# A change to a kernel

A Trainium2 kernel in Tile. Each change is traced through the code before it is run; then its result is given, and at the end why.

## The inputs

From the reference program:

~~~python
D_MODEL = 1024
BATCH = 1
SEQ = 1024
DEPTH = 1
DEC_BATCH = 8
DEC_SEQ = 1
PAST_LEN = 2048
PAGE_SIZE = 128
HEAD_DIM = 64
HEADS_PER_GROUP = 4
GROUPS = ((128, 1), (512, 4), (2048, 16))
N_GROUPS = len(GROUPS)
N_HEADS = HEADS_PER_GROUP * N_GROUPS
ATTN_WIDTH = N_HEADS * HEAD_DIM
ATTN_OUT_WIDTH = HEADS_PER_GROUP * HEAD_DIM
ROT_DIM = HEAD_DIM // 4
ROPE_THETA = 500000.0
C_CONV = D_MODEL
CONV_WIDTH = 31
D_FF = 2816
FFN_CONV_WIDTH = 3
EPS = 1e-6
NEG = -1e30
IN_WIDTH = 2 * C_CONV + 3 * ATTN_WIDTH + 2 * D_MODEL
SPLITS = (C_CONV, 2 * C_CONV, 2 * C_CONV + ATTN_WIDTH, 2 * C_CONV + 2 * ATTN_WIDTH,
          2 * C_CONV + 3 * ATTN_WIDTH, 2 * C_CONV + 3 * ATTN_WIDTH + D_MODEL)
kernel_name = 'hybrid_conformer_conv_dilated_swa_convffn_step'
_drawn_inputs = setup_inputs
def setup_inputs(seed: int = 0) -> dict:
    key = jax.random.key(seed)
    ks = iter(jax.random.split(key, 32))
    def nrm(shape, scale):
        return scale * jax.random.normal(next(ks), shape, jnp.float32)
    L = DEPTH
    w0, w1, w2 = GROUPS[0][0], GROUPS[1][0], GROUPS[2][0]
    kvs = lambda w: (L, DEC_BATCH, min(w, PAST_LEN), HEADS_PER_GROUP, HEAD_DIM)
    return {
        'x_prompt': nrm((BATCH, SEQ, D_MODEL), 1.0),
        'x_sample': nrm((DEC_BATCH, DEC_SEQ, D_MODEL), 1.0),
        'state_conv': nrm((L, DEC_BATCH, CONV_WIDTH - 1, C_CONV), 0.5),
        'cache_k_w128': nrm(kvs(w0), 1.0),
        'cache_v_w128': nrm(kvs(w0), 1.0),
        'cache_k_w512': nrm(kvs(w1), 1.0),
        'cache_v_w512': nrm(kvs(w1), 1.0),
        'cache_k_w2048': nrm(kvs(w2), 1.0),
        'cache_v_w2048': nrm(kvs(w2), 1.0),
        'state_ffn_conv': nrm((L, DEC_BATCH, FFN_CONV_WIDTH - 1, 2 * D_FF), 1.0),
        'g_mix': 1.0 + nrm((L, D_MODEL), 0.05),
        'w_in': nrm((L, D_MODEL, IN_WIDTH), D_MODEL ** -0.5),
        'w_dw': nrm((L, CONV_WIDTH, C_CONV), CONV_WIDTH ** -0.5),
        'b_dw': nrm((L, C_CONV), 0.02),
        'ln_g': 1.0 + nrm((L, C_CONV), 0.05),
        'ln_b': nrm((L, C_CONV), 0.02),
        'w_conv_out': nrm((L, C_CONV, D_MODEL), C_CONV ** -0.5),
        'w_attn_out': nrm((L, ATTN_OUT_WIDTH, D_MODEL), ATTN_OUT_WIDTH ** -0.5),
        'w_out': nrm((L, D_MODEL, D_MODEL), D_MODEL ** -0.5),
        'g_ffn': 1.0 + nrm((L, D_MODEL), 0.05),
        'w_up': nrm((L, D_MODEL, 2 * D_FF), D_MODEL ** -0.5),
        'w_fdw': nrm((L, FFN_CONV_WIDTH, 2 * D_FF), FFN_CONV_WIDTH ** -0.5),
        'b_fdw': nrm((L, 2 * D_FF), 0.02),
        'w_down': nrm((L, D_FF, D_MODEL), D_FF ** -0.5),
        'g_final': 1.0 + nrm((D_MODEL,), 0.05),
    }
def setup_inputs(seed=0):
    import zlib
    import numpy as np
    out = dict(_drawn_inputs(seed))
    spreads = {}
    factors = {'b_dw': 4.141, 'ln_g': 2.758, 'ln_b': 8.0, 'b_fdw': 4.031}
    for name, (base, spread) in spreads.items():
        noise = np.random.default_rng([zlib.crc32(name.encode()), seed]).standard_normal(out[name].shape)
        drawn = base * np.exp(spread * noise) if base else spread * noise
        out[name] = __import__('jax').numpy.asarray(drawn.astype(out[name].dtype))
    for name, factor in factors.items():
        out[name] = (out[name] * factor).astype(out[name].dtype)
    return out
~~~

## The kernel

This version passes the check below. Parts that the changes do not touch are left out, as marked.

~~~python
from collections import deque
from contextlib import ExitStack
import numpy as np
import concourse.bass as bass
import concourse.tile as tile
from concourse import mybir
from concourse._compat import with_exitstack
F32 = mybir.dt.float32
F32R = mybir.dt.float32r
AF = mybir.ActivationFunctionType
ALU = mybir.AluOpType
AX = mybir.AxisListType
P = 128
# ... lines 14 to 17 left out
NC3 = 3
CW = T // NC3
KB = DM // P
DFF = 2816
NPAIR = DFF // P
# ... lines 23 to 32 left out
EARLY = 300
GAPS = (4, 3, 2)
LAG = 1
PACE = 3
POOLK = (0, 1, 2, 3)
TURNS = ((0, 0, 0, 1, 1, 1), (2, 2, 2, 2, 2, 3))
LD = 9
RATES = (2.6, 2)
R5 = 2.5
RA = (2.5, 2.5, 3, 3)
OMAJOR = 2
B_RATE = 1
# ... lines 45 to 51 stand in the diff
class Queue:
    def __init__(self, engine, tie):
        self.engine, self.tie, self.held, self.last = engine, tie, False, None
    def __getattr__(self, name):
        op = getattr(self.engine, name)
        def issue(*args, **kwargs):
            ins = op(*args, **kwargs)
            if self.held:
                self.tie(self.last, ins)
                self.last = ins
            return ins
        return issue
@with_exitstack
def trunk_step(ctx: ExitStack, tc: tile.TileContext, A: dict):
    nc = tc.nc
    PS = bass.MemoryType.PSUM
    DR = bass.MemoryType.DRAM
    const = ctx.enter_context(tc.tile_pool(name="const", bufs=1))
    wp = ctx.enter_context(tc.tile_pool(name="wp", bufs=2))
    blk = ctx.enter_context(tc.tile_pool(name="blk", bufs=NSLOT))
    small = ctx.enter_context(tc.tile_pool(name="small", bufs=2))
    dram = ctx.enter_context(tc.tile_pool(name="dram", bufs=1, space=DR))
    psb = [tc.alloc_tile_pool(name="psa", bufs=1, space=PS)]
    ph = [tc.alloc_tile_pool(name="ph0", bufs=2)]
    def scratch(name, tag, w=4 * P):
        return ph[0].tile([P, w], F32, tag=tag, name=name)
# ... lines 78 to 80 left out
    def bank(name, tag="mm"):
        return psb[0].tile([P, 512], F32, tag=tag, name=name, bufs=psn[0][tag])
    def two_banks(name):
        return psb[0].tile([P, 2, 512], F32, tag="s", name=name, bufs=1)
    def wide(name):
        return psb[0].tile([P, NC3, 512], F32, tag="wide", name=name, bufs=2)
    def half_wide(name):
        return psb[0].tile([P, 512], F32, tag="wide", name=name, bufs=2)
    def v3(ap):
        return ap.rearrange("p (a b) -> p a b", a=NC3)
    later, second, third, taps = deque(), deque(), deque(), deque()
# ... lines 92 to 101 left out
    def pump():
        for _ in range(1 + len(later) // LD):
            advance(later)
        for _ in range(B_RATE):
            advance(second)
# ... lines 107 to 112 left out
    def drain():
        while later or second or third or taps:
# ... lines 115 to 123 left out
    pace = [PACE]
    anchor = [None]
    def after(first, then):
        if first is not None:
            tc.add_manual_dep(
                then.ins, first.ins.name,
# ... lines 130 to 132 left out
    def ready(first, then):
        tc.add_manual_dep(
            then.ins, first.ins.name,
            mybir.DependencyInfo(mybir.DependencyClass.Sync, mybir.DependencyReason.DATA),
            reason="together",
        )
# ... lines 139 to 142 left out
    def fetch_w(src, name):
        n = src.shape[-1]
        raw = wp.tile([P, 1024], F32, tag="raw", name=f"raw_{name}")[:, :n]
        return raw, nc.sync.dma_start(raw, src)
    def w_tiles(name):
        return [wp.tile([P, 1024], F32R, tag=n, name=f"{n}_{name}", bufs=WB) for n in ("hi", "lo")]
    def split_w(raw, name, extra=False):
        if extra:
            hi, lo = (slot(f"{n}_{name}", F32R, 1024) for n in ("hi", "lo"))
        else:
            hi, lo = (t[:, :raw.shape[-1]] for t in w_tiles(name))
# ... lines 154 to 159 stand in the diff
        w = split_w(raw, name, extra)
        paced(d)
        return w
    def paced(d):
        n_weights[0] += 1
        if n_weights[0] % pace[0] == 0 and cache_jobs:
            dst, s = cache_jobs.pop(0)
            after(d, nc.sync.dma_start(dst, s))
    def product(ps, w, off, xh, xl, c, ks=None, late=False, behind=None):
        n = len(xh)
        sl = cs(c) if isinstance(c, int) else c
        m = sl.stop - sl.start
        ks = ks or range(n)
        passes = [(k, i) for k in ks for i in range(3)]
        if late:
            passes = [(k, i) for k in ks for i in range(2)] + [(k, 2) for k in ks]
        for k, i in passes:
            wk = w[i // 2][:, (off + k) * P:(off + k + 1) * P]
            xk = (xl if i == 1 else xh)[k][:, sl]
            ins = nc.tensor.matmul(ps[:, :m], wk, xk, start=(k == 0 and i == 0), stop=(k == n - 1 and i == 2))
            after(behind, ins)
        return ins
    def mm_blocks(jobs, xh, xl):
        for c in range(NC3):
            for w, off, name, evac in jobs:
                ps = bank(f"{name}_{c}")
                product(ps, w, off, xh, xl, c)
                evac(c, ps[:, :CW])
                pump()
    def mm_wide(jobs, xh, xl, order):
        tiles = [wide(name) for _, _, name, _ in jobs]
        for j, c in order:
            w, off, _, evac = jobs[j]
            product(tiles[j][:, c, :], w, off, xh, xl, c)
            if c == NC3 - 1:
                evac(tiles[j][:, :, :CW])
    ONE = ((0, 0), (0, 1), (0, 2))
    def split(src, hi, lo):
        act.activation(hi, src, AF.Copy)
        dve.tensor_tensor(out=lo, in0=src, in1=hi.bitcast(F32), op=ALU.subtract)
# ... lines 200 to 210 left out
        ps = bank(f"tm_{name}", "t")
# ... lines 212 to 214 left out
    def group_starts(*groups):
        return [c * CW + off for c in groups for off in TOFF]
    def rsqrt(ps, tmp):
        y, r, u = tmp
        act.activation(y, ps, AF.Sqrt, bias=eps_col)
        dve.reciprocal(r, y)
        dve.scalar_tensor_tensor(u, r, -0.5, r, ALU.mult, ALU.mult)
        dve.scalar_tensor_tensor(y, ps, EPS, u, ALU.add, ALU.mult)
        dve.scalar_tensor_tensor(r, y, 1.5, r, ALU.add, ALU.mult)
# ... lines 224 to 227 left out
    def spread(r, name, behind=None, n=CW, d=None, tag="s"):
        offs = offsets(n)
        m = len(offs)
        d = (scratch(f"diag_{name}", "sm", m * P) if d is None else d).rearrange("p (a b) -> p a b", a=m)
        dve.tensor_tensor(
# ... lines 233 to 235 left out
            op=ALU.mult,
        )
        ps = bank(f"sp_{name}", tag)
        for j, off in enumerate(offs):
            after(behind, nc.tensor.matmul(ps[:, off:off + P], onesm, d[:, j, :], start=True, stop=True))
        return ps[:, :n]
    def add_square(s, x, sl, first, name):
# ... lines 243 to 261 left out
    w_in = A["w_in"]
# ... lines 263 to 270 left out
    hh = [slot(f"hh{k}", F32R) for k in range(KB)]
    hl = [slot(f"hl{k}", F32R) for k in range(KB)]
    first_w, x_rows = [], []
    def load_rows(c):
        for off in TOFF:
# ... lines 276 to 306 left out
    def first_rows(c):
        for i in range(3 * c, 3 * c + 3):
            sq = scratch(f"sq_n1{i}", "ca", T)
            act.activation(sq[:, :DM], x_rows[i], AF.Square, scale=DM ** -0.5, accum_out=x_sum[:, i:i + 1])
        ps = spread(token_rstd(x_sum[:, 3 * c:3 * c + 3], f"n1{c}"), f"n1{c}", end[c])
        return lambda: act.activation(rows1[:, cs(c)], ps, AF.Copy)
    def first_evac(blocks, c):
        for i in blocks:
            dve.tensor_tensor(out=first_out[i][:, cs(c)], in0=pss[c, i][:, :CW], in1=rows1[:, cs(c)], op=ALU.mult)
    def rescale(c):
        rms_rows(xs, c, rows1[:, cs(c)], G_MIX, hh, hl, "n1")
    R1, R2 = (0, 1, 2), (3, 4)
    hold(True)
    hi0 = wp.tile([P, 1024], F32R, tag="hi", name="hi_ag0", bufs=WB)
    lo0 = wp.tile([P, 1024], F32R, tag="lo", name="lo_ag0", bufs=WB)
    act.activation(hi0[:, PARTS[0]], raw0[:, PARTS[0]], AF.Copy)
# ... lines 323 to 325 left out
    dve.tensor_tensor(out=lo0, in0=raw0, in1=hi0.bitcast(F32), op=ALU.subtract)
    ws = [(hi0, lo0), split_w(first_w[0], "al0"), split_w(first_w[1], "ag1")]
# ... lines 328 to 344 left out
    ws += [split_w(first_w[2], "al1"), split_w(first_w[3], "ag2")]
# ... lines 346 to 349 left out
    anchor[0] = dve.tensor_tensor(out=first_out[1], in0=first_out[1], in1=first_out[0], op=ALU.mult)
    hold(False)
    for c in range(NC3):
# ... lines 353 to 355 left out
    nc.vector.tensor_tensor(out=first_out[3], in0=first_out[3], in1=first_out[2], op=ALU.mult)
# ... lines 357 to 363 left out
    def history():
        for i in range(2):
# ... lines 366 to 368 left out
            for k in range(4):
                nc.vector.tensor_tensor(out=t[:, k], in0=t[:, k],
                                        in1=wdw[:, 4 * i + k, 0:30].unsqueeze(1).broadcast_to([P, NS, 30]), op=ALU.mult)
                if k % 2:
                    yield
            nc.vector.tensor_reduce(out=hsum[:, 4 * i:4 * i + 4, :], in_=t, op=ALU.add, axis=AX.X)
            yield
    def rows_copy(dst, src, b0, b1, lead, part=(0, 1)):
        s = src[b0:b1, lead:].rearrange("b (p f) -> p b f", p=P)
        d = dst[b0:b1].rearrange("b (p f) -> p b f", p=P)
        n = s.shape[-1] // part[1]
        f = slice(part[0] * n, (part[0] + 1) * n)
        return d[:, :, f], s[:, :, f]
    for w in WINS:
        step, parts = {128: (8, 1), 512: (2, 1), 2048: (1, 2)}[w]
        for kv in "kv":
            for b in range(0, NS, step):
                for part in range(parts):
                    cache_jobs.append(rows_copy(A[f"o_{kv}{w}"], A[f"cache_{kv}{w}"], b, b + step, 256, (part, parts)))
    cache_jobs.append(rows_copy(A["o_convs"], A["state_conv"], 0, NS, DM))
    cache_jobs.append(rows_copy(A["o_ffns"], A["state_ffn"], 0, NS, 2 * DFF))
    u_dram = [dram.tile([P, T], F32, name=f"u_dram{k}") for k in range(KB)]
# ... lines 391 to 397 stand in the diff
        def ev_gate(c, ps):
            nc.scalar.activation(sg[:, cs(c)], ps, AF.Sigmoid)
        def ev_lin(c, ps):
            anchor[0] = nc.vector.tensor_tensor(out=u[:, cs(c)], in0=ps, in1=sg[:, cs(c)], op=ALU.mult)
        def store():
            nc.gpsimd.dma_start(u_dram[j], u)
            nc.gpsimd.dma_start(A["o_u"][j], u[:, SEQ - 30:T])
        return ev_gate, ev_lin, store
    def conv_wide(j):
# ... lines 407 to 410 left out
        nc.gpsimd.tensor_scalar(acc[:, :SEQ], u[:, :SEQ], w[:, 30:31], pv[:, B_DW, j:j + 1], ALU.mult, ALU.add)
        yield
        for d in range(1, 31):
            after(anchor[0], nc.vector.scalar_tensor_tensor(
                acc[:, d:SEQ], u[:, :SEQ - d], w[:, 30 - d:31 - d], acc[:, d:SEQ], ALU.mult, ALU.add))
            yield
        r = small.tile([P, NS], F32, tag="hr", name=f"hr{j}")
        nc.vector.scalar_tensor_tensor(r, u[:, SEQ:T], w[:, 30:31], hsum[:, j, :], ALU.mult, ALU.add)
        nc.vector.tensor_scalar(acc[:, SEQ:T], r, pv[:, B_DW, j:j + 1], None, ALU.add)
        if j == 0:
            nc.scalar.activation(c_sum, acc, AF.Copy)
        else:
            nc.vector.tensor_tensor(out=c_sum, in0=c_sum, in1=acc, op=ALU.add)
        nc.gpsimd.dma_start(c_dram[j], acc)
    glus = [glu(0, *first_out[:2]), glu(1, *first_out[2:4]), glu(2, first_out[4])]
    for j in range(KB):
        if j > 2:
            glus.append(glu(j))
# ... lines 429 to 431 left out
        if j == 0:
            taps.append(history())
            rate[0] = RATES[0]
        glus[j][2]()
        taps.append(conv_wide(j))
# ... lines 437 to 444 left out
    def rope(t, g, name):
        p = slot(f"{name}p")
        nc.vector.stream_shuffle(p, t, [i ^ 8 for i in range(32)])
        nc.vector.tensor_tensor(out=t, in0=t, in1=rope_c, op=ALU.mult)
        nc.vector.tensor_tensor(out=p, in0=p, in1=rope_s, op=ALU.mult)
        if g == 0:
            nc.vector.tensor_tensor(out=t, in0=t, in1=p, op=ALU.add)
            return t
        r = slot(f"{name}r")
        nc.vector.tensor_tensor(out=major(r, g), in0=perm(t, g), in1=perm(p, g), op=ALU.add)
        nc.vector.tensor_tensor(out=r[:, SEQ:T], in0=t[:, SEQ:T], in1=p[:, SEQ:T], op=ALU.add)
        return r
    def copy_to(t, scale):
        def ev(c, ps):
            nc.scalar.activation(t[:, cs(c)], ps, AF.Copy, scale=scale)
        return ev
# ... lines 461 to 472 left out
    def attention_unit(g, p):
# ... lines 474 to 489 left out
        ot = slot(f"ot{b}", F32, 8 * OW).rearrange("p (i c) -> p i c", c=OW)
        def values():
            ps = two_banks(f"vtr{b}")
            for i in range(8):
                nc.tensor.transpose(ps[:, i // 4, i % 4 * P:(i % 4 + 1) * P], vt[:, i * P:(i + 1) * P], ident)
            nc.scalar.activation(v, ps.rearrange("p h (i c) -> p (h i) c", c=P), AF.Copy)
# ... lines 496 to 503 stand in the diff
            mx = ot[:, i, 2 * HALF:2 * HALF + 2]
            den = ot[:, i, 2 * HALF + 2:2 * HALF + 4]
            sps = two_banks(f"s{b}{i}")
            for h in range(2):
                hs = slice(h * HALF, (h + 1) * HALF)
                after(run[0], nc.tensor.matmul(sps[:, h, :nk], q[hs, i * P:(i + 1) * P], k[hs, k0:k0 + nk],
                                               start=True, stop=True))
            for products in extra:
                products(sps[:2 * NS, 0, 2 * P:3 * P + 1])
            extra.clear()
            for h in range(2):
                nc.vector.tensor_tensor_reduce(
# ... lines 516 to 558 stand in the diff
            elif g == 1:
                nc.gpsimd.dma_start(
                    o_dram[g][p].rearrange("(b j r) c -> j r b c", j=P, r=4),
                    ot.rearrange("p (r b) c -> p r b c", b=2))
            else:
                dst = o_dram[g][p].rearrange("(m t a) c -> a m t c", m=HALF, a=2)
                for a in range(2):
                    nc.gpsimd.dma_start(dst[a], ot[a * HALF:(a + 1) * HALF])
        def sample_scores():
# ... lines 568 to 570 left out
            qb = small.tile([P, 2 * NS * (NS + 1)], F32, tag="qb", name=f"qb{b}", bufs=1)
            nc.gpsimd.memset(qb, 0.0)
            qv = qb[:, :NS * (2 * NS + 1)].rearrange("p (b x) -> p b x", x=2 * NS + 1)
            for h in range(2):
                hs = slice(h * HALF, (h + 1) * HALF)
                nc.vector.tensor_copy(qv[hs, :, h * NS:h * NS + 1], q[hs, SEQ:T].unsqueeze(2))
            def products(sps):
                for i in range(NS):
                    nc.tensor.matmul(sps, qb[:, i * 2 * NS:(i + 1) * 2 * NS], kc[:, i, :],
                                     start=(i == 0), stop=(i == NS - 1))
                sc = small.tile([2 * NS, P + 1], F32, tag="sc", name=f"sc{b}", bufs=1)
# ... lines 582 to 594 stand in the diff
        oT_l = slot(f"oTl{p}", F32R)
        oh.append(oT_h)
        ol.append(oT_l)
        parts = []
        for g in range(3):
            o2 = slot(f"o2{g}{p}", F32, 8 * OW).rearrange("p (i c) -> p i c", c=OW)
            nc.gpsimd.dma_start(o2, o_dram[g][p].rearrange("(i t) c -> t i c", t=P))
            parts.append(o2)
# ... lines 603 to 606 left out
        st = small.tile([P, 8, 8, 2], F32, tag="cmb", name=f"cmb{p}", bufs=1)
        mxs = [o[:, :, 2 * HALF:2 * HALF + 2] for o in parts]
        dens = [o[:, :, 2 * HALF + 2:2 * HALF + 4] for o in parts]
        m, f, den, t = st[:, 0], [st[:, 1 + g] for g in range(3)], st[:, 4], st[:, 5]
        after(anchor[0], nc.vector.tensor_tensor(out=m, in0=mxs[0], in1=mxs[1], op=ALU.max))
        nc.vector.tensor_tensor(out=m, in0=m, in1=mxs[2], op=ALU.max)
        for g in range(3):
            nc.vector.tensor_tensor(out=f[g], in0=mxs[g], in1=m, op=ALU.subtract)
# ... lines 615 to 619 left out
        nc.vector.tensor_tensor(out=den, in0=f[0], in1=dens[0], op=ALU.mult)
        for g in (1, 2):
            nc.vector.tensor_tensor(out=t, in0=f[g], in1=dens[g], op=ALU.mult)
            nc.vector.tensor_tensor(out=den, in0=den, in1=t, op=ALU.add)
# ... lines 624 to 626 left out
        for g in range(3):
            nc.vector.tensor_tensor(out=f[g], in0=f[g], in1=den, op=ALU.mult)
            o = parts[g][:, :, :2 * HALF].rearrange("p i (h d) -> p i h d", h=2)
            nc.vector.tensor_tensor(out=o, in0=o, in1=f[g].unsqueeze(3).broadcast_to([P, 8, 2, HALF]), op=ALU.mult)
            os_.append(parts[g][:, :, :2 * HALF])
            yield
        nc.vector.tensor_tensor(out=os_[0], in0=os_[0], in1=os_[1], op=ALU.add)
        nc.vector.tensor_tensor(out=os_[0], in0=os_[0], in1=os_[2], op=ALU.add)
        nc.vector.reciprocal(sst[:, 2:3], sst[:, 1:2])
        nc.vector.tensor_scalar(ssp, ssp, sst[:, 2:3], None, ALU.mult)
# ... lines 637 to 640 left out
        ps = two_banks(f"otr{p}")
# ... lines 642 to 645 left out
        third.append(sample_out(p))
    def sample_out(p):
# ... lines 648 to 650 left out
        for g in range(3):
# ... lines 652 to 654 left out
            for h in range(2):
                nc.gpsimd.dma_start(pb[h * HALF:(h + 1) * HALF], pp_dram[p][h, g].partition_broadcast(HALF))
            yield
            for i in range(NS):
                nc.vector.tensor_tensor_reduce(
                    out=pb[:, i, :], in0=pb[:, i, :], in1=vc[:, i, :], scale=1.0, scalar=0.0,
                    op0=ALU.mult, op1=ALU.add, accum_out=acc[:, g, i:i + 1])
            yield
        nc.vector.tensor_tensor(out=acc[:, 3], in0=acc[:, 0], in1=acc[:, 1], op=ALU.add)
        nc.vector.tensor_tensor(out=acc[:, 3], in0=acc[:, 3], in1=acc[:, 2], op=ALU.add)
        split(acc[:, 3], oh[p][:, SEQ:T], ol[p][:, SEQ:T])
    c_norm = []
    def layer_norm():
# ... lines 668 to 670 left out
        for c in ALL:
            ps = bank(f"lm{c}", "sto"[c])
            nc.tensor.matmul(ps[:, :CW], onesm, c_sum[:, cs(c)], start=True, stop=True)
            nc.scalar.activation(mub[:, cs(c)], ps[:, :CW], AF.Copy, scale=1.0 / DM)
        yield
        vs = scratch("vs", "ln", T)
        for k in range(KB):
            d = slot(f"cn{k}")
            c_norm.append(d)
            nc.gpsimd.dma_start(d, c_dram[k])
            nc.vector.tensor_tensor(out=d, in0=d, in1=mub, op=ALU.subtract)
# ... lines 682 to 690 left out
        for c in ALL:
            nc.scalar.activation(rb[:, cs(c)], spread(rl[:, 3 * c:3 * c + 3], f"lv{c}", tag="sto"[c]), AF.Copy)
        yield
        for k in range(KB):
            d = c_norm[k]
            nc.vector.tensor_tensor(out=d, in0=d, in1=rb, op=ALU.mult)
            if k % 2:
                yield
    rate[0] = RATES[1]
# ... lines 700 to 707 stand in the diff
    sb_dram = [dram.tile([P, T], F32, name=f"sb_dram{k}") for k in range(KB)]
    last_sig = [None]
    def sig_to(t):
        def ev(c, ps):
            last_sig[0] = nc.scalar.activation(t[:, cs(c)], ps, AF.Sigmoid)
        return ev
    def times(t):
        def ev(c, ps):
            nc.vector.tensor_tensor(out=t[:, cs(c)], in0=ps, in1=t[:, cs(c)], op=ALU.mult)
        return ev
# ... lines 718 to 733 left out
    def swish(k):
        d = c_norm[k]
        after(last_sig[0], nc.scalar.activation(d, d, AF.Silu, scale=pv[:, LN_G, k:k + 1], bias=pv[:, LN_B, k:k + 1]))
        sh.append(slot(f"sh{k}", F32R))
        last_sig[0] = nc.scalar.activation(sh[k], d, AF.Copy)
    def rest(k):
        sl_.append(slot(f"sl{k}", F32R))
        nc.vector.tensor_tensor(out=sl_[k], in0=c_norm[k], in1=sh[k].bitcast(F32), op=ALU.subtract)
    order = (6, 7, 4, 5, 0, 1, 2, 3)
    wat = {}
    for i in range(-2, KB):
# ... lines 745 to 752 left out
        if jj not in wat:
            wat[jj] = load_w(A["w_attn"][:, jj * 1024:(jj + 1) * 1024], f"wat{jj}")
        mm_blocks([(wat[jj], (j % 4) * 2, f"ob{j}", times(sbs[j]))], oh, ol)
# ... lines 756 to 761 left out
    ph[0].release()
    ph[0] = tc.alloc_tile_pool(name="ph1", bufs=1)
    mh, ml = [], []
    for j in range(KB):
# ... lines 766 to 770 left out
        a, b = slot(f"mh{j}", F32R), slot(f"ml{j}", F32R)
        def merge(sl, sa=sa, mb=mb, a=a, b=b):
            nc.vector.tensor_tensor(out=mb[:, sl], in0=mb[:, sl], in1=sa[:, sl], op=ALU.add)
            split(mb[:, sl], a[:, sl], b[:, sl])
        def gate(c, ps, ev=times(sa), merge=merge):
            ev(c, ps)
            merge(cs(c))
        last_one = j == KB - 1
        mm_blocks([(load_w(A["w_conv_out"][j], f"wco{j}"), 0, f"oa{j}", gate if last_one else times(sa))], sh, sl_)
        if not last_one:
            merge(slice(0, T))
        mh.append(a)
        ml.append(b)
# ... lines 784 to 790 left out
    for r in range(2):
        nc.vector.tensor_tensor(out=fst[:, :, r, :], in0=fst[:, :, r, :],
                                in1=wfd[:, :, r:r + 1].broadcast_to(shp), op=ALU.mult)
    nc.vector.tensor_tensor(out=fpre, in0=fst[:, :, 0, :], in1=fst[:, :, 1, :], op=ALU.add)
    nc.vector.tensor_tensor(out=fpre, in0=fpre, in1=bfd.unsqueeze(2).broadcast_to(shp), op=ALU.add)
    psb[0].release()
    psn[0] = PSB
    psb[0] = tc.alloc_tile_pool(name="psc", bufs=1, space=PS, reuse_waits="tile")
# ... lines 799 to 801 left out
    def add_to(t):
        def ev(ps):
            nc.vector.tensor_tensor(out=v3(t), in0=ps, in1=v3(t), op=ALU.add)
        return ev
    s2 = slot("s2")
    def out_job(j):
        nc.sync.dma_start(x1[j], x_in[j])
        return load_w(A["w_out"][j], f"wo{j}"), 0, f"xo{j}", add_to(x1[j])
    END = range(KB - 3, KB)
    for j in range(KB - 3):
        mm_wide([out_job(j)], mh, ml, ONE)
        nc.gpsimd.dma_start(x1_dram[j], x1[j])
        for c in ALL:
            add_square(s2, x1[j], cs(c), j == 0, f"n2{j}{c}")
    last = [out_job(j) for j in END]
# ... lines 817 to 838 stand in the diff
        nc.scalar.activation(acc, z, AF.Identity, scale=wfd[:, o, 2:3], bias=bfd[:, o:o + 1])
        for d, r in ((1, 1), (2, 0)):
            b = acc[:, d:SEQ]
            nc.vector.scalar_tensor_tensor(b, z[:, :SEQ - d], wfd[:, o, r:r + 1], b, ALU.mult, ALU.add)
        nc.vector.scalar_tensor_tensor(acc[:, SEQ:], z[:, SEQ:], wfd[:, o, 2:3], fpre[:, o, :], ALU.mult, ALU.add)
        nc.vector.tensor_copy(zt[:, o, :], z[:, SEQ - 2:])
        return acc
    def gated(j, ga, va):
        nc.scalar.activation(ga, ga, AF.Silu)
        nc.vector.tensor_tensor(out=va, in0=va, in1=ga, op=ALU.mult)
        nc.gpsimd.dma_start(g_dram[j], va)
    plain = [(0, "ug0"), (NPAIR, "uv0"), (1, "ug1"), (NPAIR + 1, "uv1")]
    ws = [w_first] + [load_w(A["w_up"][i], plain[i][1]) for i in (1, 2)]
    zs = [big(f"{name}z") for _, name in plain]
# ... lines 853 to 859 stand in the diff
    t5 = [slot(f"t5f{i}") for i in range(2)]
    T2, T7, T4 = [], [], []
    with tc.high_priority(2 * EARLY):
        for i in range(4):
            b11, b12 = half(x1[i], 0), half(x1[i], 1)
            b21, b22 = half(x1[i + 4], 0), half(x1[i + 4], 1)
            f7, f2, f4 = (ph[0].tile([P, HT], F32, tag=n, name=f"{n}t{i}") for n in ("s1", "s2", "s4"))
            nc.vector.tensor_tensor(out=f7, in0=b22, in1=b12, op=ALU.subtract)
            nc.vector.scalar_tensor_tensor(f2, f7, -1.0, b11, ALU.mult, ALU.subtract)
            nc.vector.scalar_tensor_tensor(f4, f2, -1.0, b21, ALU.mult, ALU.subtract)
            nc.vector.tensor_tensor(out=half(t5[i // 2], i % 2), in0=b11, in1=b12, op=ALU.subtract)
            for f, to, n in ((f2, T2, "t2"), (f7, T7, "t7"), (f4, T4, "t4")):
                t = slot(f"{n}{i}", F32R)
                split(f, half(t, 0), half(t, 1))
                to.append(t)
    def ev_plain(ps):
        nc.scalar.activation(v3(zs[3]), ps, AF.Copy)
    mm_wide([(load_w(A["w_up"][3], "uv1"), 0, "uv1", ev_plain)], h2h, h2l, ONE)
    for i in range(4):
        split(half(t5[i // 2], i % 2), half(h2h[i], 1), half(h2l[i], 1))
# ... lines 880 to 883 left out
    B11 = [half(h2h[i], 0) for i in range(4)], [half(h2l[i], 0) for i in range(4)]
    B21 = [half(h2h[i + 4], 0) for i in range(4)], [half(h2l[i + 4], 0) for i in range(4)]
    B22 = [half(h2h[i + 4], 1) for i in range(4)], [half(h2l[i + 4], 1) for i in range(4)]
    T5 = [half(h2h[i], 1) for i in range(4)], [half(h2l[i], 1) for i in range(4)]
    T2, T7, T4 = rows_of(T2), rows_of(T7), rows_of(T4)
    psb[0].release()
    psb[0] = tc.alloc_tile_pool(name="psu", bufs=1, space=PS, reuse_waits="tile")
    def pair_weights(j):
        src = A["w_ups"][j - PLAIN]
        sa = ph[0].tile([P, 1024], F32, tag="sa", name=f"sa{j}")
        paced(nc.sync.dma_start(sa, src[:, 512:1536]))
        nc.gpsimd.dma_start(sa, src[:, 1024:], accum_op=ALU.add)
        ra, d = fetch_w(src[:, :1024], f"ra{j}")
        w1 = split_w(ra, f"ra{j}")
        paced(d)
        sb = ph[0].tile([P, 1024], F32, tag="sb", name=f"sb{j}")
        w2, w3 = w_tiles(f"wb{j}"), w_tiles(f"wc{j}")
        s3, s1, s4, s2 = sa[:, :512], sa[:, 512:], sb[:, :512], sb[:, 512:]
        with tc.high_priority(EARLY):
            nc.vector.tensor_tensor(out=s2, in0=s1, in1=ra[:, 512:], op=ALU.add)
            nc.vector.tensor_tensor(out=s4, in0=s2, in1=ra[:, :512], op=ALU.add)
            for (hi, lo), parts in ((w2, (s1, s2)), (w3, (s4, s3))):
                for n, x in enumerate(parts):
# ... lines 907 to 917 stand in the diff
            for k in range(4):
                for i in range(3):
                    wk = w[i // 2][:, (off + k) * P:(off + k + 1) * P]
                    xk = (xl if i == 1 else xh)[k][:, s * SUB:(s + 1) * SUB]
                    nc.tensor.matmul(ps[:, s, :SUB], wk, xk, start=(first and k == 0 and i == 0),
                                     stop=(k == 3 and i == 2), skip_group_check=True)
    gh, gl = [None] * NPAIR, [None] * NPAIR
    def load_g(j):
# ... lines 926 to 928 left out
        gl[j] = slot(f"gl{j}", F32R) if j < CHUNKS[0][1] else ph[0].tile([P, T], F32R, tag="gl", name=f"gl{j}", bufs=7)
        split(g, gh[j], gl[j])
    def strassen_pair(j):
        w1, w2, w3, w4 = pair_weights(j)
        a, b, c = (psb[0].tile([P, 2, 512], F32, tag="q", name=f"q{n}{j}", bufs=4) for n in "abc")
        pa, pb, pc = (t[:, :, :SUB] for t in (a, b, c))
        s1, s2, s4 = (ph[0].tile([P, HT], F32, tag=n, name=f"{n}_{j}") for n in ("s1", "s2", "s4"))
        zg, zv = big(f"ug{j}z"), big(f"uv{j}z")
        first, last = j == PLAIN, j == NPAIR - 1
        c11, c12, c21, c22 = v2(half(zg, 0)), v2(half(zg, 1)), v2(half(zv, 0)), v2(half(zv, 1))
        def q3(new):
            strassen_product(c, w3, 0, B22, new)
        def q5():
            strassen_product(c, w2, 0, T5, True)
            nc.scalar.activation(v2(s4), pc, AF.Copy)
        def q7():
            strassen_product(b, w3, 4, T7, False)
            if last:
                nc.scalar.activation(c22, pb, AF.Copy, scale=-1.0)
            else:
                nc.vector.scalar_tensor_tensor(c22, pb, -1.0, v2(s4), ALU.mult, ALU.subtract)
        def q4():
            strassen_product(b, w4, 0, T4, False)
            nc.scalar.activation(c21, pb, AF.Copy, scale=-1.0)
        strassen_product(b, w1, 4, B11, True)
        nc.scalar.activation(v2(s1), pb, AF.Copy)
        strassen_product(a, w1, 0, B21, True)
        nc.vector.tensor_tensor(out=c11, in0=pa, in1=v2(s1), op=ALU.add)
        if first:
            q3(True)
            nc.scalar.activation(c12, pc, AF.Copy)
            c = psb[0].tile([P, 2, 512], F32, tag="q", name=f"qd{j}", bufs=4)
            pc = c[:, :, :SUB]
        strassen_product(b, w2, 4, T2, False)
        nc.scalar.activation(v2(s2), pb, AF.Copy)
        if first:
            nc.vector.tensor_tensor(out=c12, in0=c12, in1=v2(s2), op=ALU.add)
            strassen_product(c, w2, 0, T5, True)
            nc.scalar.activation(v2(s4), pc, AF.Copy)
            nc.vector.tensor_tensor(out=c12, in0=c12, in1=v2(s4), op=ALU.add)
            q7()
            q4()
        elif last:
            q7()
# ... lines 973 to 982 stand in the diff
            q3(False)
            nc.vector.tensor_tensor(out=c12, in0=pc, in1=v2(s2), op=ALU.add)
            q4()
        if first:
            plain_conv(0)
            plain_conv(1)
        ga = narrow_conv(j, zg, slot(f"ug{j}c"))
        va = narrow_conv(NPAIR + j, zv, slot(f"uv{j}c"))
        gated(j, ga, va)
    def v2(ap):
        return ap.rearrange("p (a b) -> p a b", a=2)
    for j in range(PLAIN, NPAIR):
        if j == NPAIR - 2:
            pace[0] = 1000
        strassen_pair(j)
    nc.gpsimd.dma_start(A["o_zt"], zt)
    psb[0].release()
    psb[0] = ctx.enter_context(tc.tile_pool(name="psd", bufs=1, space=PS, reuse_waits="tile"))
    ph[0].release()
    ph[0] = ctx.enter_context(tc.tile_pool(name="ph2", bufs=2, reuse_waits="tile"))
    x1 = [None] * KB
    def load_x1(o):
        if o < KB and x1[o] is None:
            x1[o] = slot(f"xs{o}")
            nc.sync.dma_start(x1[o], x1_dram[o])
    def down_jobs(ci):
        a, b = CHUNKS[ci]
        nk = b - a
        per = max(1, 8 // nk)
        for oo in range(KB // per):
            n = per * nk * P
            w = load_w(A["w_down"][:, a * DM + oo * n:a * DM + oo * n + n], f"wd{ci}{oo}")
            for o in range(oo * per, oo * per + per):
                load_x1(o)
                yield w, (o % per) * nk, f"dn{ci}{o}", add_to(x1[o])
                load_x1(o + 1)
    def down(ci):
        a, b = CHUNKS[ci]
        nxt = deque(range(*CHUNKS[ci + 1]))
        for i, job in enumerate(down_jobs(ci)):
# ... lines 1023 to 1029 stand in the diff
    a, b = CHUNKS[-1]
    jobs = list(down_jobs(len(CHUNKS) - 1))
    first, tiles = jobs[:2], [wide(f"dn_{i}") for i in range(2)]
    for ks in (range(b - a - 1), (b - a - 1,)):
        for i, (w, off, _, _) in enumerate(first):
            for c in ALL:
                product(tiles[i][:, c, :], w, off, gh[a:b], gl[a:b], c, ks)
    for o in range(OMAJOR):
        if o < 2:
            jobs[o][3](tiles[o][:, :, :CW])
        else:
            mm_wide([jobs[o]], gh[a:b], gl[a:b], ONE)
# ... lines 1042 to 1047 left out
    def last_block(o, c, ps):
        w, off, _, _ = jobs[o]
        sl = tokens(c)
        product(ps, w, off, gh[a:b], gl[a:b], sl)
        xk = x1[o][:, sl]
        evac = nc.vector.tensor_tensor(out=xk, in0=ps[:, :sl.stop - sl.start], in1=xk, op=ALU.add)
        q = s3q[:, :sl.stop - sl.start]
        nc.scalar.activation(q, xk, AF.Square)
        nc.vector.tensor_tensor(out=s3[:, sl], in0=s3[:, sl], in1=q, op=ALU.add)
        for _ in range(min(len(todo), TURNS[c - 1][o - OMAJOR])):
            todo.popleft()(evac)
    def last_rows(c, k, behind):
        xk = x1[k][:, tokens(c)]
        if k in POOLK:
            nc.scalar.activation(xk, xk, AF.Copy, scale=pv[:, G_FIN, k:k + 1])
            nc.gpsimd.tensor_tensor(out=xk, in0=xk, in1=rows2[:, tokens(c)], op=ALU.mult)
        else:
            after(behind, nc.vector.scalar_tensor_tensor(
                xk, xk, pv[:, G_FIN, k:k + 1], rows2[:, tokens(c)], ALU.mult, ALU.mult))
# ... lines 1067 to 1070 left out
    for c in range(LAST):
# ... lines 1072 to 1076 left out
        nc.scalar.activation(rows2[:, tokens(c)], rps, AF.Copy)
        todo.extend(lambda behind, c=c, k=k: last_rows(c, k, behind) for k in range(KB))
    turned, yg = [], {}
    t0, n = FIN[LAST][0], FIN[LAST][1] - FIN[LAST][0]
    def scale_out(o):
        yg[o] = slot(f"yg{o}", F32, n)
        nc.scalar.activation(yg[o], x1[o][:, tokens(LAST)], AF.Copy, scale=pv[:, G_FIN, o:o + 1])
    def turn_out(o):
        for i, off in enumerate(offsets(n)):
            nc.tensor.transpose(turned[o // 4][:, i, o % 4 * P:(o % 4 + 1) * P], yg[o][:, off:off + P], ident)
    for o in range(OMAJOR):
        scale_out(o)
    for o in range(OMAJOR, KB):
# ... lines 1090 to 1092 left out
        if o == KB - 2:
            turned = [wide("turned0"), wide("turned1")]
# ... lines 1095 to 1100 left out
    for i, off in enumerate(offs):
        skip = max(offs[i - 1] + P - off, 0) if i else 0
        for h in range(2):
            y = slot(f"y{i}{h}", F32, 512)
            ps = turned[h][:, i, :]
            if h:
                nc.scalar.activation(y, ps, AF.Copy, scale=r[:, i:i + 1])
            else:
                nc.vector.tensor_scalar(y, ps, r[:, i:i + 1], None, ALU.mult)
            nc.sync.dma_start(A["o_yt"][off + skip:off + P, h * 512:h * 512 + 512], y[skip:])
# ... lines 1111 to 1149 left out
def _layout(i):
# ... lines 1151 to 1165 left out
    a["w_in"] = _tiles(i["w_in"][0])
# ... lines 1167 to 1173 left out
    wd = i["w_down"][0].reshape(NPAIR, P, KB, P)
# ... lines 1175 to 1210 left out
def kernel(**inputs):
# ... lines 1212 to 1216 left out
    for name, a in arrays.items():
        args[name] = nc.dram_tensor(name, a.shape, mybir.dt.from_np(a.dtype), kind="ExternalInput").ap()
    for name, shape in _OUTS.items():
        args[name] = nc.dram_tensor(name, shape, F32, kind="ExternalOutput").ap()
# ... lines 1221 to 1224 left out
~~~

## The check

Each version is built for the chip and then run in the instruction-level simulator with its race detector on. The run must end, and the outputs must be finite and agree with the reference within bounds. A version can fail by a data race, a semaphore race, a deadlock, NaN or inf, wrong values, a read of memory that it has not written, or a refusal by the build. The simulator fills memory that was never written with NaN and refuses most reads of bytes that still belong to an earlier tile. Tile gives a tile its slot at its first write; tiles of one tag take their slots in the order in which the code first writes them, while other ready work may be reordered; a deadlock over slots is found when the kernel is built.

## Change 1, to the kernel above

~~~diff
--- before.py
+++ after.py
@@ -45,7 +45,7 @@
 FIN = ((0, 440), (440, 776), (776, T))
 HALF = 64
 OW = 2 * HALF + 4
-CHUNKS = ((0, 4), (4, 11), (11, 18), (18, 22))
+CHUNKS = ((0, 2), (2, 6), (6, 12), (12, 18), (18, 22))
 HT = T // 2
 SUB = HT // 2
 PLAIN = 2
@@ -154,6 +154,15 @@
         with tc.high_priority(EARLY):
             act.activation(hi, raw, AF.Copy)
             dve.tensor_tensor(out=lo, in0=raw, in1=hi.bitcast(F32), op=ALU.subtract)
+        return hi, lo
+    def load_by_dma(src, name):
+        raw, d = fetch_w(src, name)
+        hi, lo = w_tiles(name)
+        with tc.high_priority(EARLY):
+            act.activation(hi, raw, AF.Copy)
+            act.activation(lo, raw, AF.Copy, scale=-1.0)
+            nc.gpsimd.dma_start(lo, src, accum_op=ALU.add)
+        paced(d)
         return hi, lo
     def load_w(src, name, extra=False):
         raw, d = fetch_w(src, name)
@@ -391,7 +400,7 @@
     c_sum = scratch("c_sum", "ln", T)
     c_dram = [dram.tile([P, T], F32, name=f"c_dram{k}") for k in range(KB)]
     def in_jobs(*jobs):
-        mm_blocks([(load_w(w_in[o], name), 0, name, ev) for o, name, ev in jobs], hh, hl)
+        mm_blocks([(load_by_dma(w_in[o], name), 0, name, ev) for o, name, ev in jobs], hh, hl)
     def glu(j, sg=None, u=None):
         sg = sg or slot(f"sg{j}")
         u = u or slot(f"u{j}")
@@ -496,8 +505,8 @@
         def keys(i):
             prev = (g == 0 and i > 0) or (g == 1 and i % 2 == 1)
             return (2 * P if prev else P), ((i - 1) * P if prev else i * P), prev
-        probs, turned, exps, extra, run = {}, {}, {}, [], [None]
-        def scores(i):
+        probs, turned, exps = {}, {}, {}
+        def scores(i, run, extra):
             nk, k0, prev = keys(i)
             mask = mask_d if g == 2 else (mask_b if prev else mask_b[:, P:])
             sm = scratch(f"sm{b}{i}", "sm").rearrange("p (h k) -> p h k", h=2)
@@ -516,43 +525,37 @@
                     out=sm[:, h, :nk], in0=sps[:, h, :nk], in1=mask, scale=1.0, scalar=-3e38,
                     op0=ALU.add, op1=ALU.max, accum_out=mx[:, h:h + 1])
             nm = small.tile([P, 2], F32, tag="nm", name=f"nm{b}{i}")
-            anchor[0] = nc.vector.tensor_scalar(nm, mx, -1.0, None, ALU.mult)
+            anchor[0] = free[0] = nc.vector.tensor_scalar(nm, mx, -1.0, None, ALU.mult)
             probs[i] = scratch(f"pr{b}{i}", "pr").rearrange("p (h k) -> p h k", h=2)
             for h in range(2):
                 exps[i] = nc.scalar.activation(probs[i][:, h, :nk], sm[:, h, :nk], AF.Exp, bias=nm[:, h:h + 1],
                                                accum_out=den[:, h:h + 1])
-        def turn(i):
+        def turn(i, run, gate):
             nk = keys(i)[0]
             tps = bank(f"pt{b}{i}", "t")
             for h in range(2):
                 for kb in range(nk // P):
                     o = h * nk + kb * P
                     ins = nc.tensor.transpose(tps[:, o:o + P], probs[i][:, h, kb * P:(kb + 1) * P], ident)
-                    ready(exps[i], ins)
+                    for first in gate:
+                        ready(first, ins)
                     after(run[0], ins)
             run[0] = ins
             turned[i] = scratch(f"pk{b}{i}", "pk")
             nc.scalar.activation(turned[i][:, :2 * nk], tps[:, :2 * nk], AF.Copy)
-        def weigh(i):
+        def weigh(i, run, gate):
             nk, k0, _ = keys(i)
             ops = bank(f"o{b}{i}", "o")
             for h in range(2):
                 for kb in range(nk // P):
                     o = h * nk + kb * P
-                    ins = nc.tensor.matmul(ops[:, h * HALF:(h + 1) * HALF], turned[i][:, o:o + P],
-                                           v[:, k0 // P + kb, h * HALF:(h + 1) * HALF],
-                                           start=(kb == 0), stop=(kb == nk // P - 1))
-                    if i + 1 in exps:
-                        ready(exps[i + 1], ins)
-                    run[0] = ins
+                    run[0] = nc.tensor.matmul(ops[:, h * HALF:(h + 1) * HALF], turned[i][:, o:o + P],
+                                              v[:, k0 // P + kb, h * HALF:(h + 1) * HALF],
+                                              start=(kb == 0), stop=(kb == nk // P - 1))
+                    for ins in gate:
+                        ready(ins, run[0])
             nc.scalar.activation(ot[:, i, :2 * HALF], ops[:, :2 * HALF], AF.Copy)
-        def step(t):
-            if 0 <= t - 2:
-                weigh(t - 2)
-            if 0 <= t - 1 < 8:
-                turn(t - 1)
-            if t < 8:
-                scores(t)
+        parts = {"scores": scores, "turn": turn, "weigh": weigh, "exps": exps}
         def store():
             if g == 0:
                 nc.gpsimd.dma_start(o_dram[g][p].rearrange("(i t) c -> t i c", t=P), ot)
@@ -582,13 +585,35 @@
                 nc.vector.tensor_copy(sc, sps)
                 nc.gpsimd.dma_start(ss_dram[p][:, g, :], sc)
             return products
-        later.extend([lambda: None] * (3 if b == 0 else 0))
+        later.extend([lambda: None] * (3 if not units else 0))
         later.append(values)
-        for t in range(10):
-            later.append(lambda t=t: step(t))
-            if t == 1:
+        units.append((parts, store))
+        for i in range(8):
+            later.append(lambda n=8 * len(units) - 8 + i: step(n))
+            if i == 1:
                 later.append(lambda: later.insert(3, lambda products=sample_scores(): extra.append(products)))
-        later.append(store)
+    units, extra, free = [], [], [None]
+    STEPS = 6 * 8
+    def step(n):
+        run, gate = [None], []
+        part = lambda m: (units[m // 8][0], m % 8)
+        if 0 <= n - 2 < STEPS:
+            u, i = part(n - 2)
+            gate = [u["exps"][i], free[0]]
+        if 0 <= n - 3:
+            u, i = part(n - 3)
+            u["weigh"](i, run, gate)
+            if i == 7:
+                b = (n - 3) // 8
+                units[b][1]()
+                if b >= 4:
+                    second.append(combine(b - 4))
+        if 0 <= n - 2 < STEPS:
+            u, i = part(n - 2)
+            u["turn"](i, run, gate)
+        if n < STEPS:
+            u, i = part(n)
+            u["scores"](i, run, extra)
     oh, ol = [], []
     def combine(p):
         oT_h = slot(f"oTh{p}", F32R)
@@ -700,8 +725,8 @@
     for p, g in ((0, 0), (1, 0), (0, 1), (1, 1), (0, 2), (1, 2)):
         rate[0] = R5 if (p, g) == (1, 2) else RATES[1]
         attention_unit(g, p)
-        if g == 2:
-            later.append(lambda p=p: second.append(combine(p)))
+    for n in range(STEPS, STEPS + 3):
+        later.append(lambda n=n: step(n))
     later.append(lambda: second.append(layer_norm()))
     sa_dram = [dram.tile([P, T], F32, name=f"sa_dram{k}") for k in range(KB)]
     mb_dram = [dram.tile([P, T], F32, name=f"mb_dram{k}") for k in range(KB)]
@@ -817,22 +842,30 @@
     w_first = load_w(A["w_up"][0], "ug0", True)
     h2h, h2l = mh, ml
     rows2 = slot("rows2")
-    for c in range(NC3):
+    last_xo = [None]
+    def residual(c):
         ps = wide(f"xo_{c}")
         for i, j in enumerate(END):
             w, off, _, _ = last[i]
-            last_xo = product(ps[:, i, :], w, off, mh, ml, c)
+            last_xo[0] = product(ps[:, i, :], w, off, mh, ml, c)
             nc.vector.tensor_tensor(out=x1[j][:, cs(c)], in0=ps[:, i, :CW], in1=x1[j][:, cs(c)], op=ALU.add)
             nc.gpsimd.dma_start(x1_dram[j][:, cs(c)], x1[j][:, cs(c)])
             add_square(s2, x1[j], cs(c), False, f"n2{j}{c}")
         r = token_rstd(token_mean(s2, group_starts(c), f"n2{c}"), f"n2{c}")
         nc.scalar.activation(rows2[:, cs(c)], spread(r, f"n2{c}"), AF.Copy)
+    def normed(c):
         for k in range(KB + 1):
             if k < KB:
                 xk = x1[k][:, cs(c)]
                 nc.vector.scalar_tensor_tensor(xk, xk, pv[:, G_FFN, k:k + 1], rows2[:, cs(c)], ALU.mult, ALU.mult)
             if k:
                 split(x1[k - 1][:, cs(c)], h2h[k - 1][:, cs(c)], h2l[k - 1][:, cs(c)])
+    residual(0)
+    residual(1)
+    normed(0)
+    residual(2)
+    normed(1)
+    normed(2)
     def big(name):
         return ph[0].tile([P, T], F32, tag="z", name=name, bufs=ZB)
     def narrow_conv(o, z, acc):
@@ -853,7 +886,7 @@
     for c in range(NC3):
         ps = wide(f"up_{c}")
         for i in range(3):
-            product(ps[:, i, :], ws[i], 0, h2h, h2l, c, behind=last_xo)
+            product(ps[:, i, :], ws[i], 0, h2h, h2l, c, behind=last_xo[0])
             nc.scalar.activation(zs[i][:, cs(c)], ps[:, i, :CW], AF.Copy)
     def half(t, n):
         return t[:, n * HT:(n + 1) * HT]
@@ -907,11 +940,9 @@
                     a, b = hi[:, n * 512:n * 512 + 512], lo[:, n * 512:n * 512 + 512]
                     nc.scalar.activation(a, x, AF.Copy)
                     nc.vector.tensor_tensor(out=b, in0=x, in1=a.bitcast(F32), op=ALU.subtract)
-        w4 = [t[:, :512] for t in w_tiles(f"wd{j}")]
-        nc.gpsimd.dma_start(w4[0], src[:, 1536:])
-        nc.scalar.activation(w4[1], w4[0].bitcast(F32), AF.Copy, scale=-1.0)
-        nc.gpsimd.dma_start(w4[1], src[:, 1536:], accum_op=ALU.add)
-        return w1, w2, w3, w4
+        rd = ph[0].tile([P, 512], F32, tag="sd", name=f"rd{j}")
+        nc.sync.dma_start(rd, src[:, 1536:])
+        return w1, w2, w3, split_w(rd, f"wd{j}")
     def strassen_product(ps, w, off, x, first):
         xh, xl = x
         for s in range(2):
@@ -973,10 +1004,13 @@
             for i in range(CHUNKS[0][1]):
                 load_g(i)
             q4()
-            q5()
-            nc.vector.tensor_tensor(out=c22, in0=c22, in1=v2(s4), op=ALU.subtract)
-            q3(False)
+            strassen_product(c, w2, 0, T5, True)
+            nc.vector.tensor_tensor(out=c22, in0=c22, in1=pc, op=ALU.subtract)
             nc.vector.tensor_tensor(out=c12, in0=pc, in1=v2(s2), op=ALU.add)
+            c = psb[0].tile([P, 2, 512], F32, tag="q", name=f"qd{j}", bufs=4)
+            pc = c[:, :, :SUB]
+            q3(True)
+            nc.vector.tensor_tensor(out=c12, in0=pc, in1=c12, op=ALU.add)
         else:
             q5()
             q7()
@@ -1023,7 +1057,8 @@
             mm_wide([job], gh[a:b], gl[a:b], ONE)
             if i and nxt:
                 load_g(nxt.popleft())
-        pace[0] = 1
+        if ci:
+            pace[0] = 1
     for ci in range(len(CHUNKS) - 1):
         down(ci)
     s3 = slot("s3")
~~~

### Trace

1. The hunks, in order.
   - CHUNKS goes from four to five ranges, which touches the down weights, `gh`/`gl` and the slots.
   - `load_by_dma` is new. It uses tags raw, hi and lo, and an accumulating DMA into `lo`.
   - `in_jobs` uses it.
   - `scores`/`turn`/`weigh` take `run`, `gate` and `extra`. A global `step(n)` runs over 48 blocks with `turn` two steps late and `weigh` three, touching PSUM s, t, o and scratch sm, pr, pk, nm.
   - `combine` is queued from `step`, and three trailing steps are added.
   - The residual loop is cut into `residual` and `normed`.
   - `last_xo` becomes a list.
   - w4 goes through a new tag "sd".
   - The last pair splits q5 and q3 over two PSUM tiles.
   - `pace[0] = 1` is set only for `ci > 0`.

2. CHUNKS and weight widths. `per = max(1, 8 // nk)`. nk=2: per 4, n = 4·2·128 = 1024, 2 loads. nk=4: per 2, n = 1024, 4 loads. nk=6: per 1, n = 768, 8 loads. All fit the 1024-wide raw tile, and per divides KB=8. Ranges 0-2-6-12-18-22 cover all 22. The packing of `w_down` in `_layout` is left out, so whether it follows CHUNKS is not visible.

3. Do `load_g` calls suffice? `down(ci)` pops at i = 1..7, seven times. The next chunks have 4, 6, 6 and 4 entries, so all are loaded. The last pair loads `range(2)`, which `down(0)` uses. `gl` of 0 and 1 come from `slot`, so they survive the release of ph1. The gl tag has 7 buffers and the largest chunk is 6. Waiting loads for a following chunk need only releases by products that do not read them. Slots for x1, current gh/gl and next gh: 8+2+2+4 = 16, then 8+4+6 = 18, then 8+6+6 = 20, against 8+4+4+7 = 23, then 8+7+7 = 22 before.

4. Cache copies and pace. There are 2+8+32+2 = 44 jobs. Would some remain? Before, pace 1 covered 8+8+4 = 20 loads. Now it starts after `down(1)` and covers 8+8+4 = 20. The down loads at pace 1000 grow from 4 to 6, without a multiple of 1000 being plausible there. `load_by_dma` and `load_w` both call `paced` once, and rd is unpaced as its gpsimd DMA was. The count is equal.

5. `load_by_dma` values. hi = round(raw), lo = round(-raw) = -hi, since sign does not affect the rounding. Then `accum_op=ALU.add` adds src, giving raw - hi. Width: each `w_in[o]` has 8·128 = 1024 columns, the same as the tile. The Trainium skill's DMA page ties accumulate and cast to the GpSimd queue, and that is the queue used. That page also warns about accumulation beside other accesses to the same bytes. The earlier write is an ACT instruction on the same tile and the later readers are matmuls, all traced tile accesses that receive semaphores. No second DMA writes lo.

6. Names. `step` is also an int in the cache loop, but `def step` rebinds it before any lambda runs. `units`, `extra` and `free` are bound before the first `attention_unit` call. `combine` is bound before the queue reaches n = 42. `parts` in the unit is local.

7. Step numbers. Unit 0 appends itself first, so n = 8·1-8+i = 0..7; unit 5 gives 40..47; then 48, 49, 50.
   - n=0, 1: scores only, `run` None, and `after(None, …)` does nothing.
   - n=2: gate = exps[0] and nm of block 1; turn(0); scores(2).
   - n=3: weigh(0), turn(1), scores(3).
   - n=10: weigh(7) of unit 0, store 0, turn(0) of unit 1, scores(2) of unit 1.
   - n=49: weigh 46, turn 47. n=50: weigh 47, empty gate, store 5.
   
   Every `turned[i]` is written one step before its weigh. `combine(0)` comes at n=42 after store 4 (p=0, g=2), and `combine(1)` at 50, before the layer_norm item. That matches the unit order.

8. Do the gates close a ring? turn(n-2) waits on nm(n-1), which follows scores(n-1), tied after turn(n-3) and weigh(n-4). All are emitted earlier. pr has two buffers: while only the probs use them, pr(n) takes the buffer of pr(n-2), whose last reader turn(n-2) is emitted before scores(n) and does not need pr(n). nm(n) needs exps(n-2), earlier. pk(n-2) is read at n+1, when pk(n-3) is already done. sps has one buffer; s(n) needs the reductions of n-1, which wait on nothing later. No ring appears.

9. Sample products. The insert item follows step 1 of a unit and puts the append behind steps 2, 3 and 4, so step 5 of the same unit consumes it. Columns 256..384 of bank 0 lie beyond nk ≤ 256. Its `start` clears bits and leaves the finished scores' data, as the PSUM page says.

10. Lifetimes over the unit boundary. `values` of unit u+1 runs before weigh of blocks 5..7 of unit u. Were v single-buffered, its ACT copy would hold the s tile that scores(8u+8) needs, and a ring would arise. The allocation of `v` is in left-out lines, as is NSLOT. `ot` is seen to be `slot(...)`, and two live at once costs one more slot for three steps. The printed lines neither show a shortage nor exclude one. This remains the largest doubt.

11. `residual`/`normed`. Does normed(0) spoil what residual(2) reads? normed(0) writes x1, mh and ml in columns cs(0) only. residual(2) reads mh, ml, x1 and s2 in cs(2). normed(1) comes after residual(1) and normed(2) after residual(2). x1_dram slices are stored before scaling in program order on the same tile bytes. wide has 2 buffers; xo_2 needs only xo_0's adds. `last_xo[0]` holds residual(2)'s last matmul when read.

12. w4. rd is [P,512]; `split_w` cuts tiles to 512 and `strassen_product(b, w4, 0…)` reads k=0..3, 512 columns. "sd" adds 2 KiB per partition; the pool total cannot be formed from the printed lines. The hi/lo order wb, wc, wd is unchanged.

13. Last pair. q7 makes c22 = -pb; then T5 into c with start; c22 -= pc gives the earlier value. c12 = q5 + s2, then q3(True) into qd and c12 += pc. The closures see the rebound `c`. The sum is q5+q3+s2 as before. Each tensor_tensor has one PSUM input. Tag q: 4 buffers × 2 banks = 8 banks; the last pair needs b, a, c, qd. s4 is neither written nor read there.

14. Weighing. Values, step counts, PSUM buffers and gates all close. The riskiest new access is the late weigh reading v and writing ot while the next unit starts; for pr (while only the probs use it) and pk the order `weigh`, `turn`, `scores` inside `step` closes it, and for v it rests on a left-out allocation. The forecast is a pass, with a slot deadlock as the main alternative and space second.

Verdict before the run: it passes the check (chance of passing: 75 in 100).

### Result

The version passed the check. It also gave the right result on a Trainium2 chip.

## Why change 1 passed

A near version produced NaN or inf:

~~~text
NonfiniteError: o_dram20_1899 has 135168 nan elements, 100%
~~~

From that version to this one (the hunks that bear on the fault; 3 others are left out):

~~~diff
--- before.py
+++ after.py
@@ -592,20 +593,23 @@
             if i == 1:
                 later.append(lambda: later.insert(3, lambda products=sample_scores(): extra.append(products)))
-    units, extra = [], []
+    units, extra, free = [], [], [None]
     STEPS = 6 * 8
     def step(n):
-        run, gate = [None], None
+        run, gate = [None], []
         part = lambda m: (units[m // 8][0], m % 8)
         if 0 <= n - 2 < STEPS:
             u, i = part(n - 2)
-            gate = u["exps"][i]
+            gate = [u["exps"][i], free[0]]
         if 0 <= n - 3:
             u, i = part(n - 3)
             u["weigh"](i, run, gate)
             if i == 7:
-                units[(n - 3) // 8][1]()
+                b = (n - 3) // 8
+                units[b][1]()
+                if b >= 4:
+                    second.append(combine(b - 4))
         if 0 <= n - 2 < STEPS:
             u, i = part(n - 2)
-            u["turn"](i, run)
+            u["turn"](i, run, gate)
         if n < STEPS:
             u, i = part(n)
@@ -722,9 +726,6 @@
         rate[0] = R5 if (p, g) == (1, 2) else RATES[1]
         attention_unit(g, p)
-        if g == 2 and p == 0:
-            later.insert(len(later) - 5, lambda: second.append(combine(0)))
     for n in range(STEPS, STEPS + 3):
         later.append(lambda n=n: step(n))
-    later.append(lambda: second.append(combine(1)))
     later.append(lambda: second.append(layer_norm()))
     sa_dram = [dram.tile([P, T], F32, name=f"sa_dram{k}") for k in range(KB)]
~~~

The version holds because `combine(p)` is queued only after the store it reads from. A unit's last block is weighed three steps late, so unit 4 (p = 0, g = 2) finishes at n = 42, where (42 - 3) // 8 = 4 and i = 7. Step 42 is an item of unit 5, whose steps are 40 to 47. There `units[b][1]()` issues the store, and `if b >= 4: second.append(combine(b - 4))` follows it in code order, so Tile sees the write before the read. `combine(1)` follows store 5 at n = 50 in the same way.

The near version placed the first combine by queue position. `later.insert(len(later) - 5, ...)` ran right after unit 4 was queued, ahead of every item of unit 5. The combine could therefore issue `nc.gpsimd.dma_start(o2, o_dram[g][p]...)` before step 42 stored that tensor. The message fits: `o_dram20` is likely g = 2, p = 0, and 135168 = 1024 × 132 is the whole tensor, 100% NaN.

The deciding rule comes from the code and the check: Tile by itself gives a read a dependency on a write only if the write comes earlier in the code, and the simulator fills DRAM never written with NaN. The added gates on `turn` and `weigh` only add waits and do not bear on this NaN.

The trace in hindsight. The forecast was right. Step 7 decided it: it ran the shifted steps and found `combine(0)` at n=42 after store 4 and `combine(1)` at n=50. Recounted: 44 cache jobs, 20 loads at pace 1, 6 down loads at pace 1000, and slots 16, 18 and 20 against 23 and 22. Step 2 left the `w_down` packing open, step 10 the allocation of `v` and the slot count, and step 12 the pool total; the pass settles all three for this version. Step 9 rests on the left-out `advance`. Step 14 ranked the late use of `v` and `ot` as riskiest, while the near version broke at the order of store and combine, which step 7 had closed.

To carry over. When a software pipeline delays a unit's last stage into the next unit's steps, work out the step at which each store is issued and check that every reader of that DRAM tensor is queued after it, not at a position counted in the queue.
